# A change to a kernel

A Trainium2 kernel in raw Bass. Each change is traced through the code before it is run; then its result is given, and at the end why.

## The inputs

From the reference program:

~~~python
D_MODEL = 1024
BATCH = 1
SEQ = 256
DEPTH = 2
DEC_BATCH = 8
DEC_SEQ = 4
PAST_LEN = 2048
PAGE_SIZE = 128
D_MIX = D_MODEL
D_RET = D_MIX // 2
D_CONV = D_MIX - D_RET
N_RET_HEADS = 4
HEAD_DK = D_RET // N_RET_HEADS
HEAD_DV = D_RET // N_RET_HEADS
RET_CHUNK = 128
ROPE_BASE = 10000.0
CONV_WIDTH = 31
N_EXPERTS = 16
N_GROUPS = 4
EXPERTS_PER_GROUP = N_EXPERTS // N_GROUPS
TOP_K = 2
D_FF_EXPERT = D_MODEL
MOE_BLOCK = 128
N_MOD = 6
EPS = 1e-6
D_IN = 4 * D_RET + 2 * D_CONV
kernel_name = "hybrid_retention_conformer_grouped_moe_step"
_drawn_inputs = setup_inputs
def setup_inputs(seed: int = 0) -> dict:
    key = jax.random.key(seed)
    ks = jax.random.split(key, 24)
    L, D, E, F = DEPTH, D_MODEL, N_EXPERTS, D_FF_EXPERT
    def nrm(k, shape, s):
        return jax.random.normal(k, shape, jnp.float32) * s
    return {
        "x_prompt": nrm(ks[0], (BATCH, SEQ, D), 1.0),
        "x_sample": nrm(ks[1], (DEC_BATCH, DEC_SEQ, D), 1.0),
        "state_ret": nrm(ks[2], (L, DEC_BATCH, N_RET_HEADS, HEAD_DK, HEAD_DV), 0.5),
        "state_conv": nrm(ks[3], (L, DEC_BATCH, CONV_WIDTH - 1, D_CONV), 0.5),
        "c_prompt": nrm(ks[4], (BATCH, D), 1.0),
        "c_sample": nrm(ks[5], (DEC_BATCH, D), 1.0),
        "w_mod": nrm(ks[6], (L, D, N_MOD * D), 0.5 * D ** -0.5),
        "b_mod": nrm(ks[7], (L, N_MOD * D), 0.02),
        "g_mix_norm": 1.0 + nrm(ks[8], (L, D), 0.02),
        "w_in": nrm(ks[9], (L, D, D_IN), D ** -0.5),
        "w_conv": nrm(ks[10], (L, CONV_WIDTH, D_CONV), CONV_WIDTH ** -0.5),
        "b_conv": nrm(ks[11], (L, D_CONV), 0.02),
        "g_conv_ln": 1.0 + nrm(ks[12], (L, D_CONV), 0.02),
        "b_conv_ln": nrm(ks[13], (L, D_CONV), 0.02),
        "g_ret_gn": 1.0 + nrm(ks[14], (L, D_RET), 0.02),
        "w_out": nrm(ks[15], (L, D_MIX, D), D_MIX ** -0.5),
        "g_ffn_norm": 1.0 + nrm(ks[16], (L, D), 0.02),
        "w_router": nrm(ks[17], (D, E), D ** -0.5),
        "b_router": nrm(ks[18], (E,), 0.01),
        "w_exp_gate": nrm(ks[19], (L, E, D, F), D ** -0.5),
        "w_exp_up": nrm(ks[20], (L, E, D, F), D ** -0.5),
        "w_exp_down": nrm(ks[21], (L, E, F, D), F ** -0.5),
        "g_final": 1.0 + nrm(ks[22], (D,), 0.02),
    }
def setup_inputs(seed=0):
    import zlib
    import numpy as np
    out = dict(_drawn_inputs(seed))
    spreads = {}
    factors = {'g_conv_ln': 3.086,
     'b_conv_ln': 3.09,
     'g_ret_gn': 4.585,
     'g_final': 7.989,
     'b_router': 2.68}
    for name, (base, spread) in spreads.items():
        noise = np.random.default_rng([zlib.crc32(name.encode()), seed]).standard_normal(out[name].shape)
        drawn = base * np.exp(spread * noise) if base else spread * noise
        out[name] = __import__('jax').numpy.asarray(drawn.astype(out[name].dtype))
    for name, factor in factors.items():
        out[name] = (out[name] * factor).astype(out[name].dtype)
    return out
~~~

## The kernel

This version passes the check below. Parts that the changes do not touch are left out, as marked.

~~~python
import math
from contextlib import ExitStack
import numpy as np
import concourse.bass as bass
from concourse import mybir
L, D, SEQ, B, T_DEC = 2, 1024, 256, 8, 4
NS = B * T_DEC
T = SEQ + NS
P = 128
KC = D // P
TILES = [(0, P), (P, P), (2 * P, NS)]
H, DH = 4, 128
D_RET, D_CONV = 512, 512
CT = D_CONV // P
TAPS, HIST = 31, 30
# ... lines 16 to 20 left out
NC = 1 + B
NMOD = 6
EPS = 1e-6
NSLOT = 12
UK = 2
UQ = KC // UK
FRING = HIST + SEQ
SRING = HIST + T_DEC
R_GMIX, R_GFFN, R_BMOD, R_BCONV, R_GCLN, R_BCLN, R_GRET, R_GFIN, NROWS = 0, 8, 16, 64, 68, 72, 76, 80, 88
M_SH1, M_SC1, M_GT1, M_SH2, M_SC2, M_GT2 = 0, 8, 16, 24, 32, 40
# ... lines 31 to 86 left out
class Chain:
    def __init__(self, eng, sem):
        self.eng, self.sem, self.n = eng, sem, 0
    def link(self, ins):
        ins.then_inc(self.sem, 1)
        self.n += 1
        self.eng.wait_ge(self.sem, self.n)
def hybrid_step_kernel(nc, x_prompt, x_sample, state_ret, state_conv, c_prompt, c_sample, w_mod, b_mod, g_mix_norm,
# ... lines 95 to 100 left out
    with ctx:
        def sb(name, shape, dt=f32):
            return ctx.enter_context(nc.sbuf_tensor(name, shape, dt))
        ring = sb("ring", [P, NSLOT, UK, D])
        xT = sb("xT", [P, KC, T])
        hT = sb("hT", [P, KC, T])
        big = sb("big", [P, KC, T])
# ... lines 108 to 116 stand in the diff
        condT = sb("condT", [P, KC, 32])
        stat = sb("stat", [P, 2, T])
        rt = sb("rt", [P, 16, 3 * E])
        slot0 = sb("slot0", [P, 3])[:, :]
        wts = sb("wts", [P, 2, 3])
        slots = sb("slots", [P, 2, 3])
        nsubi = sb("nsubi", [P, E + 1], i32)
# ... lines 124 to 127 left out
        arena = sb("arena", [P, ARENA])
        ps = ctx.enter_context(nc.psum_tensor("ps", [P, 8, 512], f32))
# ... lines 130 to 151 left out
        modS = cut("setup", 2, 512)
        proj = cut("mix", 16, T)
        full = cut("mix", KC * T)
        fullv = full[:, 0:CT * (FRING + B * SRING)].rearrange("p (c w) -> p c w", c=CT)
# ... lines 156 to 168 left out
        cbt = arena[:, used["mix"] - D - H * P - 1024:used["mix"] - D - H * P] \
# ... lines 170 to 172 left out
        atok = sc
# ... lines 174 to 186 left out
        gs = cut("moe", 512)
        hs = cut("moe", 512)
# ... lines 189 to 205 left out
        def sem(name):
            return ctx.enter_context(nc.semaphore(name))
        loaded = [sem(f"unit_loaded{s}") for s in range(NSLOT)]
# ... lines 209 to 222 stand in the diff
        snew_ready states_stored Sa_stored o_done smp_done smp_copied smp_trans v_centred gn_sq gn_var gn_mixed outproj_done x_mid
        norm2_sq norm2_sum h2_ready h2_trans h2_copied logits_done lg_ready ex_ready m_ready pos_done route_ready
# ... lines 225 to 228 left out
        down_done y_copied bchain comb_done comb_used
        last_comb x_end next_sq echain""".split()
        S = {n: sem(n) for n in mix_names + moe_names}
# ... lines 232 to 235 left out
        mix_sems, moe_sems = span(mix_names), span(moe_names)
        V = type("Signals", (), S)
# ... lines 238 to 241 left out
        PRE = [3 if s >= UQ else 2 for s in range(NSLOT)]
        LOADS = [PRE[s] + E + SETUP[s] for s in range(NSLOT)]
        FREE0 = 1
        def unit_uses(s, l, k, blocks):
            return l * (PRE[s] + SETUP[s]) + blocks + (SETUP[s] + k + FREE0)
        @block.sync
        def _(sp):
            mod_v = w_mod.rearrange("l (q k p) c -> l q p k c", q=UQ, p=P)
            in_v = w_in.rearrange("l (q k p) c -> l q p k c", q=UQ, p=P)
            out_v = w_out.rearrange("l (q k p) c -> l q p k c", q=UQ, p=P)
# ... lines 252 to 255 left out
            for l in range(L):
                sp.dma_start(vrows[R_GFIN:R_GFIN + 8, l, :], g_final.rearrange("(r p) -> r p", p=P)).then_inc(in_rows, 16)
            sp.dma_start(wcrows[0:TAPS * CT, :, :], w_conv.rearrange("l t (c p) -> (t c) l p", p=P)).then_inc(in_rows, 16)
            for j in range(2):
                for q in range(UQ):
# ... lines 261 to 295 stand in the diff
                for q in range(UQ):
# ... lines 297 to 303 stand in the diff
                    for j in range(3):
                        for q in range(UQ):
                            s = j * UQ + q
                            sp.wait_ge(freed[s], unit_uses(s, l, PRE[s], b))
                            sp.sem_inc(tick, 1)
                            sp.dma_start(ring[:, s], exp_v[j][bass.ds(l * E + e, 1), q]
                                         .rearrange("a p k c -> (a p) k c")).then_inc(loaded[s], 16)
# ... lines 311 to 328 stand in the diff
            sp.wait_ge(fin_cd, 1)
            sp.dma_start(yp[:, 0, 512:D], x_tok[:, 0, 512:D]).then_inc(y_out, 16)
            sp.wait_ge(fin_cp, 4)
            sp.dma_start(yp[:, 1, 512:D], x_tok[:, 1, 512:D]).then_inc(y_out, 16)
# ... lines 333 to 336 left out
        def _(pe):
            def mm(out, lhsT, rhs, start, stop):
# ... lines 339 to 344 stand in the diff
            pe.wait_ge(c_act, 1)
            for k in range(KC):
                last = tr(ps[:, 2, k * 16:k * 16 + NC], c_tok[0:NC, k * P:(k + 1) * P], NC)
            last.then_inc(c_trans, 1)
            pe.wait_ge(in_rows, 16 * 10)
            for l in range(L):
# ... lines 351 to 354 left out
            for k in range(KC):
                if k >= 2:
                    pe.wait_ge(x_copied, k - 1)
# ... lines 358 to 366 left out
            pe.wait_ge(x_copied, KC + 1)
            feature_sum(6, big, KC).then_inc(x_summed, 1)
            pe.wait_ge(cond_ready, 1)
            pe.wait_ge(rows_copied, 2)
            def mod_slab(bank, j, loads):
                for q in range(UQ):
                    s = j * UQ + q
                    pe.wait_ge(loaded[s], loads(s))
# ... lines 375 to 380 left out
            def mod_folds(bank, c0, src):
                for m in range(4):
                    last = mm(ps[:, bank, c0 + m * 2 * NC:c0 + (m + 1) * 2 * NC], src[:, m * P:(m + 1) * P], C("fold"), True, True)
                return last
# ... lines 385 to 401 stand in the diff
                    for r in range(2):
                        last = tr(ps[:, 4 + ct // 2, (ct % 2) * 240 + r * 120:(ct % 2) * 240 + r * 120 + 120],
                                  cbt[0:120, r, ct * P:(ct + 1) * P], 120)
                    last.then_inc(V.cb_trans, 1)
# ... lines 406 to 408 left out
                for g, cols in ((G_CONV, [0, 4, 1, 5, 2, 6, 3, 7]), (G_QK, range(8)), (G_VG, range(8))):
                    for q in range(UQ):
                        s = g * UQ + q
                        pe.wait_ge(loaded[s], layer_load(0)(s))
                    for m in cols:
                        if n >= 4:
# ... lines 415 to 417 left out
                                pe.wait_ge(V.a_ready, (n - 4) // 2 + 1)
                            else:
# ... lines 420 to 425 stand in the diff
                            if m == cols[-1] and k % UK == UK - 1 and k < KC - 1:
                                last.then_inc(freed[g * UQ + k // UK], 1)
# ... lines 428 to 431 left out
                        if n == 20:
# ... lines 433 to 435 left out
                            feature_sum(6, cT, CT).then_inc(V.ln_sum, 1)
# ... lines 437 to 443 left out
                    if g == G_QK:
                        pe.wait_ge(V.a_ready, 4)
                        pe.wait_ge(V.cb_copied, 4)
# ... lines 447 to 466 left out
                pe.drain().then_inc(V.mod2_done, 1)
# ... lines 468 to 481 left out
                feature_sum(1, lnsq, CT).then_inc(V.ln_var, 1)
                pe.wait_ge(V.mod2_evac, 1)
                mod_slab(6, 0, layer_load(1))
                pe.drain().then_inc(V.mod2_done, 1)
# ... lines 486 to 504 left out
                def head_squares(h):
                    pe.wait_ge(V.gn_sq, h + 1)
                    if h == H - 1:
                        pe.wait_ge(V.var_ready, 4)
# ... lines 509 to 537 left out
                pe.wait_ge(V.var_ready, 2)
                for h in range(3):
                    head_squares(h)
                for s in range(2 * UQ, 3 * UQ):
                    pe.wait_ge(loaded[s], layer_load(2)(s))
                pe.wait_ge(V.mix_conv, 1)
                pe.wait_ge(V.var_ready, 3)
# ... lines 545 to 550 left out
                pe.wait_ge(V.var_ready, 5)
                mod_slab(1, 1, layer_load(1))
                pe.drain().then_inc(V.mod2_done, 1)
                pe.wait_ge(V.gn_mixed, 2)
                out_block(3, CONV_K)
                for m in range(4):
# ... lines 557 to 561 left out
                    if m == 0:
                        pe.wait_ge(V.mod2_evac, 3)
                        mod_turn(1, kd[:, 0, :]).then_inc(V.mod2_fold, 1)
# ... lines 565 to 569 left out
                for s in range(2 * UQ, 3 * UQ):
                    pe.sem_inc(freed[s], 1)
# ... lines 572 to 578 left out
                pe.drain().then_inc(V.mod2_done, 1)
# ... lines 580 to 603 left out
                mod_turn(7, kd[:, 1, :]).then_inc(V.mod2_fold, 1)
# ... lines 605 to 622 left out
                def combine(j):
                    for hf in range(2):
                        last = mm(ps[:, PAIR_BANKS[j][hf], 0:T], ysb[hf * 64:hf * 64 + 64, j * P:(j + 1) * P],
                                  selT[hf * 64:hf * 64 + 64, :], True, True)
                    return last
                pe.wait_ge(moe_open, l + 1)
                pe.wait_ge(V.sel0_ready, 1)
                gather().then_inc(V.g0_done, 1)
                pe.wait_ge(V.x0_copied, 1)
# ... lines 632 to 640 stand in the diff
                    with pe.Fori(0, nsub):
                        pe.reg_add(nn, nn, 1)
                        def unit(s):
                            pe.wait_ge(loaded[s], l * (16 * LOADS[s]) + e * 16 + 16 * (SETUP[s] + PRE[s] + 1))
                        pe.wait_ge(V.xg_copied, nn)
                        for k in range(KC):
# ... lines 647 to 650 left out
                            if k % UK == UK - 1 and k < KC - 1:
                                last.then_inc(freed[s], 1)
# ... lines 653 to 661 stand in the diff
                            if k % UK == 0:
                                unit(s)
# ... lines 664 to 672 stand in the diff
                        pe.wait_ge(V.sel_ready, nn)
                        pe.reg_add(taken, taken, 1)
                        pe.wait_ge(V.comb_used, taken)
                        gather().then_inc(V.gathered, 1)
                        pe.wait_ge(V.h_act, nn)
                        transposes(4, hs).then_inc(V.trans_done, 1)
                        pe.wait_ge(V.selw_ready, nn)
# ... lines 680 to 682 left out
                        pe.wait_ge(V.xrow_copied, nn)
                        transposes(1, xtok).then_inc(V.xg_trans, 1)
                        pe.wait_ge(V.hT_copied, nn)
                        pe.reg_add(taken, taken, 1)
                        pe.wait_ge(V.comb_used, taken)
# ... lines 688 to 696 left out
                pe.reg_add(nn, nn, 1)
                pe.wait_ge(V.y_copied, nn)
# ... lines 699 to 721 stand in the diff
                for k in range(4):
                    pe.wait_ge(fin_y, 4 * hf + k + 1)
                for t, (t0, m) in enumerate(TILES):
                    for k in range(4):
                        last = tr(ps[0:m, n, k * P:(k + 1) * P], hT[:, hf * 4 + k, t0:t0 + m], P)
# ... lines 727 to 729 left out
        def _(act):
            def a(out, in_, f=ACT.Copy, **kw):
                return nc.scalar.activation(out, in_, f, **kw)
            def shifted(sh, scaled, done):
                for k in range(KC):
                    act.wait_ge(scaled, k + 1)
                    a(hT[:, k, 0:SEQ], hT[:, k, 0:SEQ], ACT.Identity, bias=mod[:, sh + k, 0:1]).then_inc(done, 1)
            def root(buf):
                a(buf, buf, ACT.Sqrt).then_inc(V.rstd_ready, 1)
            act.dma_start(c_tok[0:1, :], c_prompt).then_inc(in_c, 16)
            act.dma_start(c_tok[1:NC, :], c_sample).then_inc(in_c, 16)
# ... lines 741 to 743 left out
            act.dma_start(wr[:, :, :], w_router.rearrange("(k p) e -> p k e", p=P)).then_inc(in_wr, 16)
            act.dma_start(brow[:, :], b_router.partition_broadcast(P)).then_inc(in_wr, 16)
            act.wait_ge(in_c, 32)
            a(c_sig[0:NC, :], c_tok[0:NC, :], ACT.Sigmoid).then_inc(c_sigd, 1)
            act.wait_ge(c_trans, 1)
            act.wait_ge(cpad, 1)
            a(condT[:, :, 0:NC], ps[:, 2, 0:KC * 16].rearrange("p (k c) -> p k c", k=KC)[:, :, 0:NC]).then_inc(cond_ready, 1)
            for k in range(0, KC):
                act.wait_ge(x_trans, k + 1)
                a(xT[:, k, :], ps[:, 6 + k % 2, 0:T]).then_inc(x_copied, 1)
            act.wait_ge(x_copied, KC)
            a(big[:, :, :], xT[:, :, :], ACT.Square).then_inc(x_copied, 1)
# ... lines 756 to 772 stand in the diff
                        act.wait_ge(V.a_ready, i - 1)
                    a(zsig[:, i % 2, :], ps[:, (2 * i + 1) % 4, 0:T], ACT.Sigmoid).then_inc(V.z_sig, 1)
                for n in range(16):
# ... lines 776 to 782 left out
                    if n == 11:
                        act.wait_ge(V.a_trans, 1)
                        a(atok[0:HIST, 0, :], ps[0:HIST, 4, :]).then_inc(V.atok_copied, 1)
                        a(atok[0:NS, 1, :], ps[0:NS, 5, :]).then_inc(V.atok_copied, 1)
# ... lines 787 to 795 left out
                act.wait_ge(V.cb_trans, CT)
# ... lines 797 to 800 left out
                def root_head(h):
                    act.wait_ge(V.var_ready, 3 + h)
# ... lines 803 to 805 left out
                act.wait_ge(V.var_ready, 2)
# ... lines 807 to 823 left out
                for k in range(KC):
                    act.wait_ge(V.x_mid, k + 1)
                    a(sq2[:, k, :], xT[:, k, :], ACT.Square).then_inc(V.norm2_sq, 1)
                act.wait_ge(V.var_ready, 3 + H)
# ... lines 828 to 846 left out
                act.sem_inc(mix_over, 1)
                nb = act.value_load(nsubi[0:1, E:E + 1], min_val=E, max_val=MAXBLK)
                with act.Fori(0, nb) as n:
                    act.wait_ge(V.gate_done, n + 1)
                    act.sem_inc(freed[UQ - 1], 1)
                    a(gs, ps[:, 2, :], ACT.Sigmoid).then_inc(V.sig_done, 1)
# ... lines 853 to 857 left out
                    act.sem_inc(freed[3 * UQ - 1], 1)
# ... lines 859 to 874 stand in the diff
            for n, (hf, t) in enumerate(((0, 0), (0, 1), (0, 2), (1, 1))):
# ... lines 876 to 879 left out
        def _(dve):
            v = nc.vector
            def bc(ap2, n):
                return ap2.unsqueeze(1).to_broadcast([ap2.shape[0], n, ap2.shape[1]])
            def bl(ap2, n):
                return ap2.unsqueeze(2).to_broadcast([ap2.shape[0], ap2.shape[1], n])
# ... lines 886 to 888 left out
            v.tensor_tensor(c_tok[0:NC, :], c_tok[0:NC, :], c_sig[0:NC, :], ALU.mult).then_inc(c_act, 1)
            dve.wait_ge(rows_trans, 1)
# ... lines 891 to 900 stand in the diff
                ch.link(v.tensor_scalar(dst, src, 1.0 / n, EPS, ALU.mult, ALU.add))
                v.reciprocal(dst, dst).then_inc(V.var_ready, 1)
            def modulated(ch, bank, sh, sca, nth, scaled):
                smp = hT[:, :, SEQ:T].rearrange("p k (b t) -> p k b t", b=B)
                xs = xT[:, :, SEQ:T].rearrange("p k (b t) -> p k b t", b=B)
                v.tensor_tensor(smp, xs, mod[:, sca:sca + KC, 1:NC].unsqueeze(3).to_broadcast([P, KC, B, T_DEC]), ALU.mult)
                inverse_var(ch, stat[:, 1, :], ps[:, bank, 0:T], D)
                dve.wait_ge(V.rstd_ready, nth)
                ch.link(v.tensor_tensor(hT[:, :, SEQ:T], hT[:, :, SEQ:T], bc(stat[:, 1, SEQ:T], KC), ALU.mult))
                v.tensor_tensor(smp, smp, mod[:, sh:sh + KC, 1:NC].unsqueeze(3).to_broadcast([P, KC, B, T_DEC]), ALU.add)
                for k in range(KC):
                    v.scalar_tensor_tensor(hT[:, k, 0:SEQ], xT[:, k, 0:SEQ], mod[:, sca + k, 0:1], stat[:, 1, 0:SEQ],
                                           ALU.mult, ALU.mult).then_inc(scaled, 1)
            def add_gated(ch, bank_of, gt, arrived, done, blocks):
                for m in blocks:
                    dve.wait_ge(arrived, m + 1)
                    src = ps[:, bank_of(m), :]
                    v.tensor_tensor(rtmp[:, m, :].rearrange("p (b t) -> p b t", b=B), src[:, SEQ:T].rearrange("p (b t) -> p b t", b=B),
                                    bl(mod[:, gt + m, 1:NC], T_DEC), ALU.mult).then_inc(V.dchain, 1)
                    ch.n += 1
                    v.scalar_tensor_tensor(xT[:, m, 0:SEQ], src[:, 0:SEQ], mod[:, gt + m, 0:1], xT[:, m, 0:SEQ],
# ... lines 922 to 935 stand in the diff
                    src = fold.rearrange("p (m n c) -> p n m c", m=4, n=2)
                    return v.tensor_tensor(o, src, bm.unsqueeze(3).to_broadcast([P, 2, 4, NC]), ALU.add)
                def turned(bank, kk):
                    return ps[:, bank, :].rearrange("p (m k n c) -> p m k n c", m=4, k=2, n=2)[:, :, kk, :, 0:NC]
                def add_turned(bank, j):
                    o = mod[:, j * KC:(j + 1) * KC, :].rearrange("p (n m) c -> p m n c", n=2)
                    bm = vec[:, R_BMOD + j * KC:R_BMOD + (j + 1) * KC].rearrange("p (n m) -> p m n", n=2)
                    ch.link(v.tensor_tensor(o, turned(bank, 0), bm.unsqueeze(3).to_broadcast([P, 4, 2, NC]), ALU.add))
                    return v.tensor_tensor(o, turned(bank, 1), o, ALU.add)
# ... lines 945 to 956 stand in the diff
                    dve.wait_ge(V.inproj_done, 2 * i + 1)
                    v.tensor_tensor(fullv[:, i, HIST:FRING], src[:, 0:SEQ], zsig[:, i % 2, 0:SEQ], ALU.mult)
                    v.tensor_tensor(rtmp[:, i, :], src[:, SEQ:T], zsig[:, i % 2, SEQ:T], ALU.mult)
                    v.tensor_tensor(fullv[:, i, FRING:].rearrange("p (b w) -> p b w", b=B)[:, :, HIST:],
                                    src[:, SEQ:T].rearrange("p (b t) -> p b t", b=B),
                                    zsig[:, i % 2, SEQ:T].rearrange("p (b t) -> p b t", b=B), ALU.mult).then_inc(V.a_ready, 1)
# ... lines 963 to 991 left out
                dve.sem_inc(V.conv_ready, 1)
# ... lines 993 to 1013 left out
                v.tensor_tensor(cT, cT, bc(stat[:, 0, :], CT), ALU.subtract).then_inc(V.ln_centered, 1)
# ... lines 1015 to 1020 left out
                dve.wait_ge(V.atok_stored, 16)
                dve.wait_ge(V.hist_stored, 16 * (1 + B))
# ... lines 1023 to 1046 left out
                def sample_state(i):
                    h = STATE_ORDER[i]
                    dve.wait_ge(V.snew_done, i + 1)
                    for g in range(2):
                        part = S_h[h][:, g * 512:(g + 1) * 512]
# ... lines 1052 to 1056 left out
                def head_mix(h):
                    dve.wait_ge(V.rstd_ready, 3 + h)
                    ch.link(v.tensor_tensor(oS[:, h, :], ps[:, HEAD_BANK[h], 0:T], gn_rstd[:, h, :], ALU.mult))
                    v.tensor_tensor(hT[:, h, :], oS[:, h, :], proj[:, 12 + h, :], ALU.mult).then_inc(V.gn_mixed, 1)
                dve.wait_ge(V.ln_var, 1)
                inverse_var(ch, stat[:, 1, :], ps[:, 1, 0:T], D_CONV)
                dve.wait_ge(V.rstd_ready, 2)
                v.tensor_tensor(cT, cT, bc(stat[:, 1, :], CT), ALU.mult).then_inc(V.ln_scaled, 1)
# ... lines 1065 to 1073 left out
                v.tensor_tensor(hT[:, 4:8, :], cT, lnsq, ALU.mult).then_inc(V.mix_conv, 1)
                dve.wait_ge(V.mod2_fold, 1)
                for j in range(2):
                    add_mod_bias(ps[:, 6, j * 128:j * 128 + KC * NC], 2 + j).then_inc(V.mod2_added, 1)
# ... lines 1078 to 1088 left out
                add_turned(1, 4).then_inc(V.mod2_added, 1)
# ... lines 1090 to 1106 left out
                dve.wait_ge(in_wr, 32)
# ... lines 1108 to 1187 left out
                add_turned(7, 5).then_inc(V.route_ready, 1)
                dve.wait_ge(V.route_ready, 1)
                dve.sem_inc(routed, 1)
# ... lines 1191 to 1193 left out
                dve.sem_inc(mix_over, 1)
                def take(j):
                    for c, bank in ((j, PAIR_BANKS[j][0]), (4 + j, PAIR_BANKS[j][1])):
                        v.scalar_tensor_tensor(xT[:, c, 0:SEQ], ps[:, bank, 0:SEQ], mod[:, M_GT2 + c, 0:1], xT[:, c, 0:SEQ],
                                               ALU.mult, ALU.add)
                        last = v.tensor_tensor(rtmp[:, c, :], ps[:, bank, SEQ:T], rtmp[:, c, :], ALU.add)
                    last.then_inc(V.comb_used, 1)
                nb = dve.value_load(nsubi[0:1, E:E + 1], min_val=E, max_val=MAXBLK)
                with dve.Fori(0, nb) as n:
# ... lines 1203 to 1213 left out
                    for t in range(3):
                        last = v.tensor_scalar(sel1[:, t, :], iota[:, 0:BLK], slots[:, 1, t:t + 1], None, ALU.is_equal)
# ... lines 1216 to 1229 stand in the diff
                    v.tensor_tensor(hs, ps[:, 3, :], hs, ALU.mult).then_inc(V.h_act, 1)
                    dve.wait_ge(V.trans_done, n + 1)
# ... lines 1232 to 1234 left out
                dve.drain()
# ... lines 1236 to 1239 left out
                for i, c in enumerate(CHUNKS):
                    dve.wait_ge(V.last_comb, i // 2 + 1)
                    src = ps[:, PAIR_BANKS[i // 2][i % 2], :]
                    v.tensor_tensor(rtmp[:, c, :].rearrange("p (b t) -> p b t", b=B), src[:, SEQ:T].rearrange("p (b t) -> p b t", b=B),
                                    bl(mod[:, M_GT2 + c, 1:NC], T_DEC), ALU.mult).then_inc(V.echain, 1)
                    ech.n += 1
# ... lines 1246 to 1261 stand in the diff
            dve.wait_ge(fin_rs, 1)
            v.reciprocal(stat[:, 1, :], stat[:, 1, :]).then_inc(fin_rs, 1)
            dve.wait_ge(fin_rs, 3)
            for k in range(KC):
                v.scalar_tensor_tensor(hT[:, k, :], xT[:, k, :], vecT[:, 0, R_GFIN + k:R_GFIN + k + 1], stat[:, 1, :],
                                       ALU.mult, ALU.mult).then_inc(fin_y, 1)
            for t in (0, 2):
                m = TILES[t][1]
                dve.wait_ge(fin_tr, 3 + t + 1)
                v.tensor_copy(x_tok[0:m, t, 512:D], ps[0:m, 3 + t, :]).then_inc(fin_cd, 1)
        @block.gpsimd
        def _(pool):
# ... lines 1274 to 1296 stand in the diff
                win = fullv[:, :, FRING:].rearrange("p c (b w) -> p c b w", b=B)
                slot = cprod.rearrange("p (k c s) -> p k c s", k=8, c=CT)
                flat = cprod.rearrange("p (k w) -> p k w", k=8)
                csum = cpsum.rearrange("p (c s) -> p c s", c=CT)
                for rnd in range(4):
# ... lines 1302 to 1314 left out
                            pc.link(gp.tensor_tensor(flat[:, 0:half], flat[:, 0:half], flat[:, half:2 * half], ALU.add))
                    if rnd in (1, 2):
# ... lines 1317 to 1325 stand in the diff
                pool.wait_ge(V.conv_ready, 1)
                for h in (2, 3):
# ... lines 1328 to 1334 stand in the diff
                for i, h in enumerate(STATE_ORDER):
                    if i >= 2:
                        pool.wait_ge(V.snew_done, i - 1)
                    gp.tensor_tensor(vmasks[i % 2][0:NS, :].rearrange("p (b e) -> p b e", b=B),
                                     vt[0:NS, 2, h * P:(h + 1) * P].unsqueeze(1).to_broadcast([NS, B, DH]),
                                     C("smask")[0:NS].unsqueeze(2).to_broadcast([NS, B, DH]), ALU.mult).then_inc(V.vmask_ready, 1)
                for i, h in enumerate(STATE_ORDER):
# ... lines 1342 to 1351 stand in the diff
                pool.sem_inc(tick, 1)
                pool.drain()
                pool.dma_reset(mix_sems)
                pool.sem_clear(mix_sems)
                pool.drain().then_inc(mix_open, 1)
                pool.wait_ge(layer_done, 3 * l + 3)
                pool.sem_inc(tick, 1)
                pool.drain()
                pool.dma_reset(moe_sems)
                pool.sem_clear(moe_sems)
                pool.drain().then_inc(moe_open, 1)
# ... lines 1363 to 1377 left out
~~~

## The check

Each version is built for the chip and then run in the instruction-level simulator with its race detector on. The run must end, and the outputs must be finite and agree with the reference within bounds. A version can fail by a data race, a semaphore race, a deadlock, NaN or inf, wrong values, a read of memory that it has not written, or a refusal by the build. The simulator fills memory that was never written with NaN and refuses most reads of bytes that still belong to an earlier tile.

## Change 1, to the kernel above

~~~diff
--- before.py
+++ after.py
@@ -108,9 +108,6 @@
         cst = sb("cst", [P, NCONST])
         vecT = sb("vecT", [P, L, NROWS])
         wcT = sb("wcT", [P, L, TAPS * CT])
-        modN = sb("modN", [P, 2, KC * NC])
-        vec = sb("vec", [P, NROWS])
-        wc = sb("wc", [P, TAPS * CT])
         mod = sb("mod", [P, NMB, NC])
         wr = sb("wr", [P, KC, E])
         brow = sb("brow", [P, E])
@@ -209,14 +206,14 @@
         freed = [sem(f"unit_freed{s}") for s in range(NSLOT)]
         in_const, in_x, in_c, in_rows, in_wr = (sem(n) for n in ("in_const", "in_x", "in_c", "in_rows", "in_wr"))
         (cpad, c_sigd, c_act, c_trans, cond_ready, x_trans, x_copied, rows_trans, rows_copied, mod_done, mod_evac,
-         fold_done, mod_added) = (sem(n) for n in (
+         fold_done) = (sem(n) for n in (
              "cpad", "c_sigd", "c_act", "c_trans", "cond_ready", "x_trans", "x_copied", "rows_trans", "rows_copied",
-             "mod_done", "mod_evac", "fold_done", "mod_added"))
+             "mod_done", "mod_evac", "fold_done"))
         mix_open, moe_open, y_out, fin_cp = (sem(n) for n in ("mix_open", "moe_open", "y_out", "fin_cp"))
         cb_loaded, routed, x_summed = sem("cb_loaded"), sem("routed"), sem("x_summed")
         tick = sem("tick")
         mix_over, layer_done = sem("mix_over"), sem("layer_done")
-        mix_names = """h_scaled h2_scaled var_ready rstd_ready vectors_ready h_ready cb_trans cb_copied pad_ready
+        mix_names = """h_scaled h2_scaled var_ready rstd_ready sh_ready hs_ready h_ready cb_trans cb_copied pad_ready
         inproj_done z_sig a_ready proj_copied conv_ready sconv_ready a_trans atok_copied atok_stored hist_stored rot_ready
         qd_ready ln_sum ln_centered ln_sq ln_var ln_scaled ln_sig mix_conv score_done sc_ready v_trans v_copied
         k_trans kd_ready g_sig st_done s1_copied sf_ready sf_stored Sa_loaded Sb_loaded vmask_ready snew_done
@@ -261,35 +258,30 @@
                     s = j * UQ + q
                     sp.wait_ge(freed[s], 1)
                     sp.sem_inc(tick, 1)
-                    sp.dma_start(ring[:, s], mod_v[0, q, :, :, j * D:(j + 1) * D]).then_inc(loaded[s], 16)
+                    sp.dma_start(ring[:, s], mod_v[0, q, :, :, (1 - j) * D:(2 - j) * D]).then_inc(loaded[s], 16)
             blk = sp.alloc_register("blocks_before")
             sp.reg_mov(blk, 0)
-            next_layer = sp.alloc_register("next_layer")
-            sp.reg_mov(next_layer, 0)
             def conv_load(layer, uses):
                 for q in range(UQ):
                     s = G_CONV * UQ + q
                     sp.wait_ge(freed[s], uses(s))
                     sp.sem_inc(tick, 1)
-                    sp.dma_start(ring[:, s], in_v[bass.ds(layer, 1), q, :, :, 2 * D:3 * D]
-                                 .rearrange("a p k c -> (a p) k c")).then_inc(loaded[s], 16)
+                    sp.dma_start(ring[:, s], in_v[layer, q, :, :, 2 * D:3 * D]).then_inc(loaded[s], 16)
             conv_load(0, lambda s: 1)
-            with sp.Fori(0, L) as l:
+            for l in range(L):
                 b0 = sp.snap(blk)
                 for j in (G_QK, G_VG):
                     for q in range(UQ):
                         s = j * UQ + q
                         sp.wait_ge(freed[s], unit_uses(s, l, 0, b0))
                         sp.sem_inc(tick, 1)
-                        sp.dma_start(ring[:, s], in_v[bass.ds(l, 1), q, :, :, j * D:(j + 1) * D]
-                                     .rearrange("a p k c -> (a p) k c")).then_inc(loaded[s], 16)
+                        sp.dma_start(ring[:, s], in_v[l, q, :, :, j * D:(j + 1) * D]).then_inc(loaded[s], 16)
                 def mod_load(group, k, layer, part):
                     for q in range(UQ):
                         s = group * UQ + q
                         sp.wait_ge(freed[s], unit_uses(s, l, k, b0))
                         sp.sem_inc(tick, 1)
-                        sp.dma_start(ring[:, s], mod_v[bass.ds(layer, 1), q, :, :, part * D:(part + 1) * D]
-                                     .rearrange("a p k c -> (a p) k c")).then_inc(loaded[s], 16)
+                        sp.dma_start(ring[:, s], mod_v[layer, q, :, :, part * D:(part + 1) * D]).then_inc(loaded[s], 16)
                 mod_load(2, 1, l, 2)
                 mod_load(0, 1, l, 3)
                 mod_load(1, 1, l, 4)
@@ -297,7 +289,7 @@
                     s = 2 * UQ + q
                     sp.wait_ge(freed[s], unit_uses(s, l, 2, b0))
                     sp.sem_inc(tick, 1)
-                    sp.dma_start(ring[:, s], out_v[bass.ds(l, 1), q].rearrange("a p k c -> (a p) k c")).then_inc(loaded[s], 16)
+                    sp.dma_start(ring[:, s], out_v[l, q]).then_inc(loaded[s], 16)
                 mod_load(1, 2, l, 5)
                 with sp.Fori(0, E) as e:
                     b = sp.snap(blk)
@@ -311,18 +303,15 @@
                     sp.wait_ge(routed, l + 1)
                     nsub = sp.value_load(nsubi[0:1, bass.ds(e, 1)], min_val=1, max_val=MAXSUB)
                     sp.reg_add(blk, blk, nsub)
-                with sp.If(l < L - 1):
-                    sp.reg_add(next_layer, next_layer, 1)
-                    nxt = sp.snap(sp.snap(next_layer) + 0, min_val=1, max_val=L - 1)
+                if l < L - 1:
                     b1 = sp.snap(blk)
                     for j in range(2):
                         for q in range(UQ):
                             s = j * UQ + q
                             sp.wait_ge(freed[s], unit_uses(s, l, PRE[s], b1))
                             sp.sem_inc(tick, 1)
-                            sp.dma_start(ring[:, s], mod_v[bass.ds(nxt, 1), q, :, :, j * D:(j + 1) * D]
-                                         .rearrange("a p k c -> (a p) k c")).then_inc(loaded[s], 16)
-                    conv_load(nxt, lambda s: unit_uses(s, l, PRE[s], b1))
+                            sp.dma_start(ring[:, s], mod_v[l + 1, q, :, :, (1 - j) * D:(2 - j) * D]).then_inc(loaded[s], 16)
+                    conv_load(l + 1, lambda s: unit_uses(s, l, PRE[s], b1))
             yp = y_prompt[0].rearrange("(r p) d -> p r d", p=P)
             sp.wait_ge(fin_cp, 2)
             sp.dma_start(yp[:, :, 0:512], x_tok[:, 0:2, 0:512]).then_inc(y_out, 16)
@@ -339,6 +328,8 @@
                 return nc.tensor.matmul(out, lhsT, rhs, start=start, stop=stop, skip_group_check=True)
             def tr(out, in_, n):
                 return nc.tensor.transpose(out, in_, ident[0:n, 0:n])
+            nn = pe.alloc_register("block_count")
+            taken = pe.alloc_register("chunks_taken")
             for s in range(NSLOT):
                 pe.sem_inc(freed[s], 1)
             pe.wait_ge(in_const, 16)
@@ -385,17 +376,16 @@
             for j in range(2):
                 mod_slab(j, j, lambda s: 16)
                 pe.drain().then_inc(mod_done, 1)
-            for j in range(2):
-                pe.wait_ge(mod_evac, j + 1)
-                mod_folds(3 + j, 0, modS[:, j, :]).then_inc(fold_done, 1)
-            pe.wait_ge(mod_added, 2)
-            pe.wait_ge(x_copied, KC)
-            pe.wait_ge(in_wr, 32)
             def mod_turn(bank, src):
                 for m in range(4):
                     last = tr(ps[:, bank, m * P:(m + 1) * P], src[:, m * P:(m + 1) * P], P)
                 return last
-            with pe.Fori(0, L) as l:
+            for j in range(2):
+                pe.wait_ge(mod_evac, j + 1)
+                mod_turn(2 + j, modS[:, j, :]).then_inc(fold_done, 1)
+            pe.wait_ge(x_copied, KC)
+            pe.wait_ge(in_wr, 32)
+            for l in range(L):
                 pe.wait_ge(mix_open, l + 1)
                 pe.wait_ge(cb_loaded, l * 16 + 16)
                 for ct in range(CT):
@@ -420,6 +410,8 @@
                                 pe.wait_ge(V.z_sig, (n - 4) // 2 + 1)
                         for k in range(KC):
                             if n == 0:
+                                if k == 0:
+                                    pe.wait_ge(V.hs_ready, 1)
                                 pe.wait_ge(V.h_ready, k + 1)
                             last = mm(ps[:, n % 4, 0:T], ring[:, g * UQ + k // UK, k % UK, m * P:(m + 1) * P], hT[:, k, :],
                                       k == 0, k == KC - 1)
@@ -632,9 +624,7 @@
                 transposes(1, xtok).then_inc(V.gt0_done, 1)
                 pe.wait_ge(V.route_ready, 1)
                 pe.sem_inc(mix_over, 1)
-                nn = pe.alloc_register("block_count")
                 pe.reg_mov(nn, 0)
-                taken = pe.alloc_register("chunks_taken")
                 pe.reg_mov(taken, 2)
                 with pe.Fori(0, E) as e:
                     nsub = pe.value_load(nsubi[0:1, bass.ds(e, 1)], min_val=1, max_val=MAXSUB)
@@ -653,9 +643,8 @@
                             if k == 3:
                                 pe.wait_ge(V.y_copied, nn)
                                 pe.wait_ge(V.selT_copied, nn)
-                                combine(0).then_inc(V.comb_done, 1)
-                            if k == 6:
-                                combine(1).then_inc(V.comb_done, 1)
+                                for j in range(3):
+                                    combine(j).then_inc(V.comb_done, 1)
                         last.then_inc(V.gate_done, 1)
                         for k in range(KC):
                             s = UQ + k // UK
@@ -664,9 +653,7 @@
                             last = half_products(3, xg, s, k)
                             if k % UK == UK - 1 and k < KC - 1:
                                 last.then_inc(freed[s], 1)
-                            if k == 1:
-                                combine(2).then_inc(V.comb_done, 1)
-                            if k == 4:
+                            if k == 0:
                                 pe.wait_ge(V.comb_used, taken)
                                 combine(3).then_inc(V.comb_done, 1)
                         last.then_inc(V.up_done, 1)
@@ -699,23 +686,24 @@
                 pe.wait_ge(V.selT_copied, nn)
                 for j in range(3):
                     combine(j).then_inc(V.last_comb, 1)
-                with pe.If(l < L - 1):
+                if l < L - 1:
                     mod_slab(2, 0, layer_load(PRE[0] + E))
                     pe.drain().then_inc(mod_done, 1)
                 pe.wait_ge(V.x_end, 4)
                 combine(3).then_inc(V.last_comb, 1)
+                if l < L - 1:
+                    pe.wait_ge(mod_evac, 2 * l + 3)
+                    mod_turn(2, gs).then_inc(fold_done, 1)
                 for i, c in enumerate(CHUNKS):
                     pe.wait_ge(V.next_sq, i + 1)
                     last = mm(ps[:, 6, 0:T], ones, big[:, c, :], i == 0, i == KC - 1)
                 last.then_inc(x_summed, 1)
-                with pe.If(l < L - 1):
+                if l < L - 1:
                     mod_slab(3, 1, layer_load(PRE[UQ] + E))
                     pe.drain().then_inc(mod_done, 1)
-                    for j in range(2):
-                        pe.wait_ge(mod_evac, 2 * l + 3 + j)
-                        last = mod_turn(2 + j, (gs, hs)[j])
-                    last.then_inc(fold_done, 1)
-                pe.drain().then_inc(layer_done, 1)
+                    pe.wait_ge(mod_evac, 2 * l + 4)
+                    mod_turn(3, hs).then_inc(fold_done, 1)
+                pe.sem_inc(layer_done, 1)
             pe.wait_ge(mix_open, L + 1)
             n = 0
             for hf in range(2):
@@ -756,17 +744,19 @@
             for j in range(2):
                 act.wait_ge(mod_done, j + 1)
                 a(modS[:, j, :], ps[:, j, :]).then_inc(mod_evac, 1)
-            with act.Fori(0, L) as l:
+            for l in range(L):
                 act.wait_ge(mix_open, l + 1)
+                vec = vecT[:, l, :]
+                act.wait_ge(V.var_ready, 1)
+                root(stat[:, 1, :])
+                act.wait_ge(V.sh_ready, 1)
+                shifted(M_SH1, V.h_scaled, V.h_ready)
                 act.wait_ge(V.pad_ready, 1)
                 for ct in range(CT):
                     act.wait_ge(V.cb_trans, ct // 2 * 2 + 2)
                     a(fullv[:, ct, FRING:].rearrange("p (b w) -> p b w", b=B)[:, :, 0:HIST],
                       ps[:, 4 + ct // 2, (ct % 2) * 240:(ct % 2) * 240 + 240].rearrange("p (b w) -> p b w", b=B)) \
                         .then_inc(V.cb_copied, 1)
-                act.wait_ge(V.var_ready, 1)
-                root(stat[:, 1, :])
-                shifted(M_SH1, V.h_scaled, V.h_ready)
                 for i in range(4):
                     act.wait_ge(V.inproj_done, 2 * i + 2)
                     if i >= 2:
@@ -859,16 +849,16 @@
                     a(ysb, ps[:, 0, :]).then_inc(V.y_copied, 1)
                 act.wait_ge(mix_open, l + 2)
                 def evac_next(j):
-                    with act.If(l < L - 1):
-                        act.wait_ge(mod_done, 2 * l + 3 + j)
-                        a((gs, hs)[j], ps[:, 2 + j, :]).then_inc(mod_evac, 1)
+                    act.wait_ge(mod_done, 2 * l + 3 + j)
+                    a((gs, hs)[j], ps[:, 2 + j, :]).then_inc(mod_evac, 1)
                 for i, c in enumerate(CHUNKS):
                     act.wait_ge(V.x_end, i + 1)
                     a(big[:, c, :], xT[:, c, :], ACT.Square).then_inc(V.next_sq, 1)
-                    if i == 5:
+                    if i == 5 and l < L - 1:
                         evac_next(0)
-                evac_next(1)
-                act.drain().then_inc(layer_done, 1)
+                if l < L - 1:
+                    evac_next(1)
+                act.sem_inc(layer_done, 1)
             act.wait_ge(mix_open, L + 1)
             act.wait_ge(fin_rs, 2)
             a(stat[:, 1, :], stat[:, 1, :], ACT.Sqrt).then_inc(fin_rs, 1)
@@ -891,10 +881,6 @@
             v.tensor_copy(vecT[:, :, :], ps[:, 0, 0:L * P].rearrange("p (l r) -> p l r", l=L)[:, :, 0:NROWS]).then_inc(rows_copied, 1)
             v.tensor_copy(wcT[:, :, :], ps[:, 1, 0:L * P].rearrange("p (l r) -> p l r", l=L)[:, :, 0:TAPS * CT]).then_inc(rows_copied, 1)
             dve.wait_ge(rows_copied, 2)
-            for j in range(2):
-                dve.wait_ge(fold_done, j + 1)
-                v.tensor_copy(modN[:, j, :], ps[:, 3 + j, 0:KC * NC]).then_inc(mod_added, 1)
-            dve.wait_ge(mod_added, 2)
             dve.wait_ge(in_const, 16)
             dve.wait_ge(x_copied, KC)
             def inverse_var(ch, dst, src, n):
@@ -922,14 +908,11 @@
                                            ALU.mult, ALU.add)
                     dve.wait_ge(V.dchain, ch.n)
                     v.tensor_tensor(xT[:, m, SEQ:T], xT[:, m, SEQ:T], rtmp[:, m, :], ALU.add).then_inc(done, 1)
-            with dve.Fori(0, L) as l:
+            for l in range(L):
                 ch = Chain(dve, V.dchain)
                 ech = Chain(dve, V.echain)
                 dve.wait_ge(mix_open, l + 1)
-                v.tensor_copy(vec[:, :], vecT[:, bass.ds(l, 1), :].rearrange("p a r -> p (a r)"))
-                v.tensor_copy(wc[:, :], wcT[:, bass.ds(l, 1), :].rearrange("p a r -> p (a r)"))
-                v.memset(fullv[:, :, 0:HIST], 0.0).then_inc(V.pad_ready, 1)
-                dve.drain()
+                vec, wc = vecT[:, l, :], wcT[:, l, :]
                 def add_mod_bias(fold, j):
                     o = mod[:, j * KC:(j + 1) * KC, :].rearrange("p (n m) c -> p n m c", n=2)
                     bm = vec[:, R_BMOD + j * KC:R_BMOD + (j + 1) * KC].rearrange("p (n m) -> p n m", n=2)
@@ -945,12 +928,26 @@
                 def scale_to_gain(sca, gain):
                     return v.scalar_tensor_tensor(mod[:, sca:sca + KC, :], mod[:, sca:sca + KC, :], 1.0,
                                                   bl(vec[:, gain:gain + KC], NC), ALU.add, ALU.mult)
-                add_mod_bias(modN[:, 0, :], 0)
-                ch.link(add_mod_bias(modN[:, 1, :], 1))
+                dve.wait_ge(fold_done, 2 * l + 1)
+                ch.link(add_turned(2, 1))
                 ch.link(scale_to_gain(M_SC1, R_GMIX))
-                dve.sem_inc(V.vectors_ready, 1)
+                smp = hT[:, :, SEQ:T].rearrange("p k (b t) -> p k b t", b=B)
+                v.tensor_tensor(smp, xT[:, :, SEQ:T].rearrange("p k (b t) -> p k b t", b=B),
+                                mod[:, M_SC1:M_SC1 + KC, 1:NC].unsqueeze(3).to_broadcast([P, KC, B, T_DEC]), ALU.mult)
                 dve.wait_ge(x_summed, l + 1)
-                modulated(ch, 6, M_SH1, M_SC1, 1, V.h_scaled)
+                inverse_var(ch, stat[:, 1, :], ps[:, 6, 0:T], D)
+                dve.wait_ge(V.rstd_ready, 1)
+                ch.link(v.tensor_tensor(hT[:, :, SEQ:T], hT[:, :, SEQ:T], bc(stat[:, 1, SEQ:T], KC), ALU.mult))
+                for k in range(KC):
+                    if k == 2:
+                        dve.wait_ge(fold_done, 2 * l + 2)
+                        add_turned(3, 0).then_inc(V.sh_ready, 1)
+                        dve.wait_ge(V.sh_ready, 1)
+                        v.tensor_tensor(smp, smp, mod[:, M_SH1:M_SH1 + KC, 1:NC].unsqueeze(3).to_broadcast([P, KC, B, T_DEC]), ALU.add) \
+                            .then_inc(V.hs_ready, 1)
+                    v.scalar_tensor_tensor(hT[:, k, 0:SEQ], xT[:, k, 0:SEQ], mod[:, M_SC1 + k, 0:1], stat[:, 1, 0:SEQ],
+                                           ALU.mult, ALU.mult).then_inc(V.h_scaled, 1)
+                v.memset(fullv[:, :, 0:HIST], 0.0).then_inc(V.pad_ready, 1)
                 def gate_in(i):
                     dve.wait_ge(V.z_sig, i + 1)
                     src = ps[:, (2 * i) % 4, :]
@@ -1216,14 +1213,13 @@
                     last.then_inc(V.bchain, 1)
                     dve.wait_ge(V.bchain, n * 3 + 3)
                     v.tensor_tensor(sel[:, :, :], sel[:, :, :], sel1[:, :, :], ALU.add).then_inc(V.sel_ready, 1)
-                    for j in range(2):
+                    for j in range(3):
                         dve.wait_ge(V.comb_done, n * 4 + j + 1)
                         take(j)
                     dve.wait_ge(V.sig_done, n + 1)
                     v.tensor_tensor(hs, ps[:, 2, :], gs, ALU.mult).then_inc(V.gated, 1)
-                    for j in range(2, 4):
-                        dve.wait_ge(V.comb_done, n * 4 + j + 1)
-                        take(j)
+                    dve.wait_ge(V.comb_done, n * 4 + 4)
+                    take(3)
                     dve.wait_ge(V.up_done, n + 1)
                     dve.sem_inc(freed[2 * UQ - 1], 1)
                     dve.wait_ge(V.gated, n + 1)
@@ -1246,16 +1242,7 @@
                     v.scalar_tensor_tensor(xT[:, c, 0:SEQ], src[:, 0:SEQ], mod[:, M_GT2 + c, 0:1], xT[:, c, 0:SEQ], ALU.mult, ALU.add)
                     dve.wait_ge(V.echain, ech.n)
                     v.tensor_tensor(xT[:, c, SEQ:T], xT[:, c, SEQ:T], rtmp[:, c, :], ALU.add).then_inc(V.x_end, 1)
-                with dve.If(l < L - 1):
-                    dve.wait_ge(fold_done, l + 3)
-                    for j in range(2):
-                        o = modN[:, j, :].rearrange("p (m n c) -> p m n c", m=4, n=2)
-                        v.tensor_copy(o, turned(2 + j, 0)).then_inc(V.echain, 1)
-                    dve.wait_ge(V.echain, ech.n + 2)
-                    for j in range(2):
-                        o = modN[:, j, :].rearrange("p (m n c) -> p m n c", m=4, n=2)
-                        v.tensor_tensor(o, turned(2 + j, 1), o, ALU.add)
-                dve.drain().then_inc(layer_done, 1)
+                dve.sem_inc(layer_done, 1)
             dve.wait_ge(mix_open, L + 1)
             dve.wait_ge(x_summed, L + 1)
             v.tensor_scalar(stat[:, 1, :], ps[:, 6, 0:T], 1.0 / D, EPS, ALU.mult, ALU.add).then_inc(fin_rs, 1)
@@ -1274,23 +1261,22 @@
             gp = nc.gpsimd
             hist_v = state_conv.rearrange("l b t c -> l (b t) c").rearrange("l (r p) c -> l p r c", p=120)
             pool.dma_start(cbt[0:120, :, :], hist_v[0]).then_inc(cb_loaded, 16)
-            next_layer = pool.alloc_register("next_layer")
-            pool.reg_mov(next_layer, 0)
             pool.sem_inc(mix_open, 1)
             pool.sem_inc(moe_open, 1)
-            pool.wait_ge(x_summed, 1)
-            with pool.Fori(0, L) as l:
-                pool.dma_start(conv_s[bass.ds(l, 1), :, 0:HIST - T_DEC, :].rearrange("a b t c -> (a b) (t c)"),
-                               state_conv[bass.ds(l, 1), :, T_DEC:HIST, :].rearrange("a b t c -> (a b) (t c)")).then_inc(V.hist_stored, 16)
+            pool.wait_ge(rows_copied, 2)
+            for l in range(L):
+                vec, wc = vecT[:, l, :], wcT[:, l, :]
+                pool.wait_ge(x_summed, l + 1)
+                pool.dma_start(conv_s[l, :, 0:HIST - T_DEC, :].rearrange("b t c -> b (t c)"),
+                               state_conv[l, :, T_DEC:HIST, :].rearrange("b t c -> b (t c)")).then_inc(V.hist_stored, 16)
                 ret_v = state_ret.rearrange("l b h d e -> l h d b e")
                 rets_v = ret_s.rearrange("l b h d e -> l h d b e")
                 def state(h):
                     return S_h[h].rearrange("p (b e) -> p b e", b=B)
                 def dstate(v5, h):
-                    return v5[bass.ds(l, 1), h].rearrange("a d b e -> (a d) b e")
+                    return v5[l, h]
                 for h in (0, 1):
                     pool.dma_start(state(h), dstate(ret_v, h)).then_inc(V.Sa_loaded, 16)
-                pool.wait_ge(V.vectors_ready, 1)
                 pool.wait_ge(V.cb_copied, CT)
                 pool.wait_ge(V.a_ready, CT)
                 pc = Chain(pool, V.pchain)
@@ -1317,9 +1303,9 @@
                         pc.link(gp.tensor_tensor(csum, csum, slot[:, 0], ALU.add))
                 gp.tensor_tensor(cT[:, :, SEQ:T], csum, slot[:, 0], ALU.add).then_inc(V.sconv_ready, 1)
                 pool.wait_ge(V.atok_copied, 2)
-                pool.dma_start(conv_p[bass.ds(l, 1), 0].rearrange("a t c -> (a t) c"), atok[0:HIST, 0, :]).then_inc(V.atok_stored, 16)
+                pool.dma_start(conv_p[l, 0], atok[0:HIST, 0, :]).then_inc(V.atok_stored, 16)
                 for b in range(B):
-                    pool.dma_start(conv_s[bass.ds(l, 1), b, HIST - T_DEC:HIST, :].rearrange("a t c -> (a t) c"),
+                    pool.dma_start(conv_s[l, b, HIST - T_DEC:HIST, :],
                                    atok[b * T_DEC:(b + 1) * T_DEC, 1, :]).then_inc(V.hist_stored, 16)
                 pool.wait_ge(V.a_trans, 1)
                 pool.wait_ge(V.sconv_ready, 1)
@@ -1328,7 +1314,7 @@
                     pool.dma_start(state(h), dstate(ret_v, h)).then_inc(V.Sb_loaded, 16)
                 pool.wait_ge(V.v_copied, 3)
                 pool.wait_ge(V.sf_ready, 1)
-                pool.dma_start(ret_p[bass.ds(l, 1), 0].rearrange("a h d e -> (a d) h e"),
+                pool.dma_start(ret_p[l, 0].rearrange("h d e -> d h e"),
                                sf.rearrange("p (h e) -> p h e", h=H)).then_inc(V.sf_stored, 16)
                 pool.wait_ge(V.mod2_fold, 1)
                 pool.wait_ge(V.gn_mixed, H)
@@ -1342,10 +1328,8 @@
                     pool.wait_ge(V.snew_ready, i + 1)
                     pool.dma_start(dstate(rets_v, h), state(h)).then_inc(V.states_stored if i < 2 else V.Sa_stored, 16)
                 pool.wait_ge(V.sf_stored, 16)
-                with pool.If(l < L - 1):
-                    pool.reg_add(next_layer, next_layer, 1)
-                    nxt = pool.snap(pool.snap(next_layer) + 0, min_val=1, max_val=L - 1)
-                    pool.dma_start(cbt[0:120, :, :], hist_v[bass.ds(nxt, 1)].rearrange("a p r c -> (a p) r c")).then_inc(cb_loaded, 16)
+                if l < L - 1:
+                    pool.dma_start(cbt[0:120, :, :], hist_v[l + 1]).then_inc(cb_loaded, 16)
                 pool.wait_ge(V.states_stored, 32)
                 pool.wait_ge(V.Sa_stored, 32)
                 pool.wait_ge(mix_over, 3 * l + 3)
~~~

### Trace

1. The diff, in order.
- Buffers: `modN`, `vec`, `wc` go. Semaphores: `mod_added` and `vectors_ready` go; `sh_ready` and `hs_ready` join `mix_names`.
- SP: Python layer loop, plain indices; the two modulation slabs load in swapped order.
- PE: registers hoisted; setup turns go to banks 2 and 3; new `hs_ready` wait; `combine` calls moved; two separate end turns; `layer_done` by `sem_inc`.
- ACT: root and shift come before the `cb_copied` copies; `evac_next` is under Python `if`; drain gone.
- DVE: `modulated` is unrolled for the first norm with the shift added at k=2; memset is later; `take(2)` is earlier; drains gone.
- Pool: waits `rows_copied` 2 and `x_summed` l+1; direct indices.

2. Slab parts. At j=0, `(1 - j) * D:(2 - j) * D` is columns D:2D, part 1, the scale; j=1 gives part 0. `add_turned(2, 1)` writes mod blocks 8..15 = `M_SC1`, and `add_turned(3, 0)` writes 0..7 = `M_SH1`. Layer 1 loads have the same swap, with slab 0 in bank 2 and slab 1 in bank 3. Values agree.

3. Does the turned form fit setup? `modS[:, j, :]` is 512 wide on all 128 partitions, copied from a whole bank by ACT. `mod_turn` makes four 128x128 transposes, filling 512 columns, and `turned` splits 4·2·2·32 = 512. The same `mod_slab` feeds the later layer, where this reading already worked. Shapes close.

4. Are banks 2 and 3 free in setup? Bank 2 held the c transposes; ACT reads them and increments `cond_ready`, which PE waits before the slabs. The printed row copies read banks 0 and 1. Then in-projection n=2 and n=3 overwrite banks 2 and 3. PE waits `hs_ready` 1 at n=0, k=0. DVE increments it after `wait_ge(V.sh_ready, 1)`, hence after both reads of bank 3, and bank 2 was read earlier. No bank meets two engines.

5. Counts. Setup gives `fold_done` 1, 2 and `mod_evac` 1, 2. Layer 0 end: PE waits `mod_evac` 3, turns gs, `fold_done` 3; then waits 4, turns hs, `fold_done` 4. DVE waits 2l+1 and 2l+2: 1, 2, then 3, 4. The last layer does none. `x_summed` is 1, 2, 3; DVE and Pool wait l+1, and the tail waits L+1 = 3.

6. Can the new `mod_evac` 3 wait lock? ACT evacuates after i=5, needing `x_end` 6. DVE needs `last_comb` 3 for that, given by combine(0..2) already issued. PE waits `x_end` 4, issues combine(3), then waits. It does not need `next_sq` first, and ACT needs no sum from PE. No cycle.

7. First norm chain. DVE reads `xT` samples for `smp` before `x_summed`. In layer 1 the last `xT` write has `x_end` 8 and the drain is gone. The Trainium skill's VectorE page warns that a same-engine read-after-write needs a semaphore or an intervening op. Three `ch.link` calls, each waited, stand between; the queue is strict FIFO, and the kernel's chain relies on a later completion covering earlier writes. The multiply of hT is linked before the shift is added. `add_turned` links its first write, and `sh_ready` covers its second. ACT waits `sh_ready` 1 before using the bias. PE needs `hs_ready` for sample columns and `h_ready` k+1 for the others.

8. ACT order. ACT waits `var_ready`, `sh_ready`, then `h_scaled` 1..8, then `pad_ready`. Of ACT, DVE needs only `rstd_ready` 1 meanwhile, then issues memset. Does PE need `cb_copied` sooner? The printed wait is under `g == G_QK`, after the convolution group; lines 406 to 408 are not printed. No cycle is shown. The memset touches arena bytes that may be gs, hs or modS; DVE waited `fold_done` 2l+2 at k=2, so both turns have finished reading.

9. Pool and constants. Pool reads `wcT` after `rows_copied` 2. ACT reads `vecT` after `var_ready` from DVE, which itself waited `rows_copied` 2. `bass.ds` removal preserves the shapes: `in_v[l, q, ...]` is [128,2,1024] as is `ring[:, s]`; `ret_v[l, h]` is d,b,e; `conv_s[l, b, 26:30, :]` is [4,512].

10. `combine` moves. Block 1: at gate k=3 combine 0, 1, 2 give `comb_done` 1..3; gate finishes; at up k=0 PE waits `comb_used` 2, then combine(3). DVE takes 0, 1, 2 before `sig_done`, so 2 is reached. Do pairs 0..2 share banks? The layer end issues `combine(j)` for 0..2 with no wait between, and the old combine(2) had no wait on takes 0 or 1, so they are distinct. Gate and up banks 2 and 3 are excluded. Prior reads of the other banks are met by `xg_copied`, `y_copied`, `selT_copied`, and the takes by the `taken` waits. Middle blocks repeat with +4; lines holding the remaining `taken` steps are left out. DVE waits `n * 4 + 4` for take(3). No cycle.

11. `sem_inc(layer_done)` without drain. The skill's PSUM page says a sequencer increment can fire with engine work in flight. Can Pool's clear of `moe_sems` meet a late increment? PE's last is `last_comb` 4, waited by DVE. DVE's last is `x_end` 8, waited by ACT. ACT's last is `next_sq` 8, waited by PE. Each waiter increments `layer_done` afterwards, and in-order completion covers earlier increments. `fold_done`, `mod_evac` and `x_summed` are not in the cleared set. The clear is ordered.

12. What memory does the lost drain leave open? Only `mod_turn(3, hs)` on PE can be in flight when Pool starts layer 1 and loads `S_h[0]`, `S_h[1]`. Do these overlap hs? The layout lines are left out. The only printed wait on `Sa_stored` is Pool's, before `mix_open` l+2, yet the MoE loop writes gs and hs without waiting for that `mix_open`. If the Sa buffers are heads 0 and 1 (the order is unprinted), sharing those bytes would already race. Separation is indicated, not proved.

13. Layer 1 start on other engines. PE's transposes into banks 4 and 5 follow `next_sq` 8, hence all DVE takes. `mix_open` 2 follows the clear of mix semaphores, so `dchain` restarts at zero with the new `Chain`. Final `xT` reads lie behind `x_summed` 3 and `fin_rs` waits.

14. Weighing. No printed line yields a certain fault. The riskiest new access is the early read and overwrite of banks 2 and 3, closed by `pe.wait_ge(V.hs_ready, 1)`. The residual risk is a data race of `mod_turn(3, hs)` with the state load, resting on unprinted layout; next is an unprinted `cb_copied` wait. The forecast is a pass.

Verdict before the run: it passes the check (chance of passing: 77 in 100).

### Result

The version passed the check.

## Why change 1 passed

A near version failed with a data race:

~~~text
RaceCondition: Single-core race (core 0)
WRITE(arena) without proper synchronization with prior op WRITE(arena) which is DVE instruction #6, but this WRITE is only synchronized with DVE instructions through #5.
Prior Instruction I-2936 : DVE Memset wait:S[mix_open]>=1 out=[dt.float32@arena_set+4608:[[14848, 128], [558, 4], [1, 30]]] mode=Const constant=0  update:S[pad_ready]++1
Current Instruction I-2451 : ACT Activation wait:S[mod_done]>=1 out=[dt.float32@arena_set+5632:[[14848, 128], [1, 512]]] in=[dt.float32@ps_set:[[4096, 128], [1, 512]], 0, 1, 0] func=ActivationFunctionType.Copy  update:S[mod_evac]++1
~~~

From that version to this one:

~~~diff
--- before.py
+++ after.py
@@ -914,5 +914,4 @@
                 dve.wait_ge(mix_open, l + 1)
                 vec, wc = vecT[:, l, :], wcT[:, l, :]
-                v.memset(fullv[:, :, 0:HIST], 0.0).then_inc(V.pad_ready, 1)
                 def add_mod_bias(fold, j):
                     o = mod[:, j * KC:(j + 1) * KC, :].rearrange("p (n m) c -> p n m c", n=2)
@@ -949,4 +948,5 @@
                     v.scalar_tensor_tensor(hT[:, k, 0:SEQ], xT[:, k, 0:SEQ], mod[:, M_SC1 + k, 0:1], stat[:, 1, 0:SEQ],
                                            ALU.mult, ALU.mult).then_inc(V.h_scaled, 1)
+                v.memset(fullv[:, :, 0:HIST], 0.0).then_inc(V.pad_ready, 1)
                 def gate_in(i):
                     dve.wait_ge(V.z_sig, i + 1)
~~~

The likeliest break was the pad memset. `modS` and `fullv` both lie in `arena`, and in the near version `v.memset(fullv[:, :, 0:HIST], 0.0)` followed `dve.wait_ge(mix_open, l + 1)`, which Pool grants at the start, and no wait on `mod_evac` or `fold_done`. The message names that pair: the memset, waiting `mix_open` >= 1, writes from `arena_set+4608` in four runs of 30 floats spaced 558, and ACT's copy into `modS`, 512 floats at +5632, waits only `mod_done` >= 1. The offsets count floats, since `proj` takes 16·288 = 4608 floats ahead of `full`. The third run starts at 4608 + 2·558 = 5724, inside 5632 to 6144. Nothing ordered the two writes.

In the passing version the memset stands after the `for k in range(KC)` loop. At k == 2 DVE meets `dve.wait_ge(fold_done, 2 * l + 2)`. PE raises that count from `mod_turn`, after `mod_evac`, so ACT's copies and PE's reads of `modS` are complete before the zeros are written. In layer 1 the same wait covers the turns of `gs` and `hs`.

Before the change, the memset stood early too, but behind `dve.wait_ge(mod_added, 2)`, itself behind `fold_done`; the change removed that wait. The deciding rule, from the message, is that overlapping writes on two engines need a semaphore path. ACT writes the sample history into `fullv` only after `pad_ready`.

On a chip. No chip run of this version is shown, and a pass in the simulator leaves that open.

The trace in hindsight. The forecast was right. Step 8 decided it: it placed the memset after `fold_done` 2l+2 and saw that its bytes "may be gs, hs or modS"; the message confirms the `modS` overlap. Step 14 ranked the reuse of banks 2 and 3 as riskiest, yet the near run failed on the arena memset. Steps 8 and 12 rested on left-out lines: whether PE waits `cb_copied` sooner, and the arena layout. The pass settles both for the checker: no deadlock, and no race between `mod_turn(3, hs)` and the state load. Step 10's uncertainty over the `taken` steps is settled likewise; step 7's reliance on one later completion covering earlier writes is settled only in the simulator.

To carry over. When a change removes a wait such as `mod_added`, list every later write into shared arena bytes that the wait had ordered, and find for each the new semaphore path from the old bytes' last writer and reader.
